# A change to a kernel

A Trainium2 kernel in raw Bass. Each change is traced through the code before it is run; then its result is given, and at the end why.

## The inputs

From the reference program:

~~~python
D_MODEL = 1024
BATCH = 1
SEQ = 512
DEPTH = 1
PLE_DIM = 256
HEAD_DIM = 64
D_CONF = 3 * D_MODEL // 8
D_SHORT = 3 * D_MODEL // 8
D_POOL = D_MODEL - D_CONF - D_SHORT
D_IN = 2 * D_CONF + 3 * D_SHORT + D_POOL
IN_SPLITS = tuple(int(v) for v in np.cumsum([D_CONF, D_CONF, D_SHORT, D_SHORT, D_SHORT]))
CONF_KERNEL = 31
SHORT_KERNEL = 3
POOL_WINDOWS = (2, 4, 8, 16)
N_POOL_GROUPS = len(POOL_WINDOWS)
POOL_GROUP = D_POOL // N_POOL_GROUPS
N_EXPERTS = 32
TOP_K = 4
D_EXPERT = D_MODEL
SWIGLU_LIMIT = 7.0
SWIGLU_ALPHA = 1.702
MOE_BLOCK = 128
LN_EPS = 1e-5
DEEPNORM_ALPHA = float((2 * DEPTH) ** 0.25)
DEEPNORM_BETA = float((8 * DEPTH) ** -0.25)
ATTN_WIDTH = D_MODEL // 2
ATTN_HEADS = 8
ATTN_HEAD_DIM = ATTN_WIDTH // ATTN_HEADS
DILATED_PAIRS = ((128, 1), (512, 4), (2048, 16))
ATTN_BLOCK = 128
ROPE_THETA = 10000.0
HGRN_WIDTH = D_MODEL - ATTN_WIDTH
HGRN_EXPAND = 128
HGRN_HEADS = HGRN_WIDTH // HGRN_EXPAND
HGRN_CHUNK = 16
NORM_EPS = 1e-6
def setup_inputs(seed=0):
    out = dict(first_inputs(seed))
    for name, value in second_inputs(seed + 1).items():
        if name != "x":
            out[name + "_2"] = value
    return out
def setup_inputs(seed=0):
    import zlib
    import numpy as np
    out = dict(_drawn_inputs(seed))
    spreads = {}
    factors = {'conv_a_b': 2.698,
     'ln_a_b': 3.908,
     'router_b': 2.71,
     'b_gate_up': 7.932,
     'b_down': 5.238,
     'norm1_w_2': 4.296,
     'hgrn_norm_w_2': 6.846,
     'norm2_w_2': 13.47,
     'final_norm_w_2': 7.444}
    for name, (base, spread) in spreads.items():
        noise = np.random.default_rng([zlib.crc32(name.encode()), seed]).standard_normal(out[name].shape)
        drawn = base * np.exp(spread * noise) if base else spread * noise
        out[name] = __import__('jax').numpy.asarray(drawn.astype(out[name].dtype))
    for name, factor in factors.items():
        out[name] = (out[name] * factor).astype(out[name].dtype)
    return out
~~~

## The kernel

This version passes the check below. Parts that the changes do not touch are left out, as marked.

~~~python
from contextlib import ExitStack
import numpy as np
import concourse.bass as bass
from concourse import mybir
ALU = mybir.AluOpType
ACT = mybir.ActivationFunctionType
AX = mybir.AxisListType
F32 = mybir.dt.float32
F32R = mybir.dt.float32r
I32 = mybir.dt.int32
U32 = mybir.dt.uint32
P = 128
S = 512
# ... lines 14 to 22 left out
E = 32
TOPK = 4
# ... lines 25 to 30 left out
CAP = 96
BLOCKS = (S * TOPK + E * (CAP - 1)) // CAP
TABLE = BLOCKS + 4
LEAST_BLOCKS = -(-S * TOPK // CAP)
MAX_PER_EXPERT = -(-S // CAP)
META = 64
NB_META = 57
META_T = META - 1
META_LAST = META - 2
CHUNKS = 2
ROUNDS = 3
GU_PIECES = 8
PIECES = 12
ORDER = [0, 1, 10, 11, 2, 3, 4, 5, 6, 7, 8, 9]
PLACE = [ORDER.index(i) for i in range(PIECES)]
# ... lines 46 to 66 left out
CH = 4096
# ... lines 68 to 83 left out
for _name, _n in (("conv_a_w", NC_T * CONV_A), ("conv_a_b", NC_T), ("ln_a_g", NC_T), ("ln_a_b", NC_T),
                  ("conv_b_w", NC_T * CONV_B), ("pool_scale", 2), ("ln1_g", KT), ("ln1_b", KT),
                  ("norm1", KT), ("norm2", KT), ("hg_norm", HG_HEADS), ("lb", 2 * HG_HEADS),
                  ("eps", 2), ("expert", 1)):
# ... lines 88 to 99 left out
    def wait(self, but=0):
        self.eng.wait_ge(self.sem, self.base + self.n - but)
def build(nc, a):
    ctx = ExitStack()
    with ctx:
# ... lines 105 to 109 left out
        with ExitStack() as alias:
            ring_r = [alias.enter_context(nc.sbuf_tensor(f"ring_r{n}", [P, w], F32R)) for n, w in enumerate(parts)]
# ... lines 112 to 124 left out
        meta = sb("meta", [1, META], I32)
        small = sb("small", [P, 128])
        bank = [ctx.enter_context(nc.psum_tensor(f"bank{i}", [P, 512], F32)) for i in range(8)]
# ... lines 128 to 131 left out
        def ring_at(at, n, of=None):
# ... lines 133 to 140 left out
        ones = cst[:, P:2 * P]
        before = cst[:, 2 * P:3 * P]
        xT = v(0, KT * S).rearrange("p (k t) -> p k t", k=KT)
        x_hi = ring_at(5 * CH, KT * S, ring_r).rearrange("p (k t) -> p k t", k=KT)
        x_lo = ring_at(4 * CH, KT * S, ring_r).rearrange("p (k t) -> p k t", k=KT)
# ... lines 146 to 158 left out
        AV, AG, CG, BV, BG, PL = [0, 2, 4], [1, 3, 5], [6, 8, 10], [7, 9, 11], [14, 15, 16], [12, 13]
# ... lines 160 to 186 left out
        bias_wide = v(12288, 4 * 512)
        bias_row = v(4096, 4 * 512)[CAP:CAP + 1, :]
# ... lines 189 to 198 left out
        raw_w = [ring_at(n * HW, HW) for n in range(PIECES)]
        w_lo = [ring_at(n * HW, HW, ring_r) for n in range(PIECES)]
# ... lines 201 to 252 left out
        on = c2[:, 2 * S:6 * S].rearrange("p (j c) -> p j c", j=TT)
# ... lines 254 to 277 left out
        names = """xT_in consts_in xtok_in start_in ln_rows_in late_in table_zeroed h_out scattered y_out z_ready z_evac
            pads_ready conv_ready sq_ready mean_ready var_ready std_ready ln_a_ready sgl_ready pool_in_ready
            pool_ready short_ready zhi_done zlo_done lgT_ready pool_out_ready mixT_ready mix_ready mix_evac v1_ready s1_ready hn_ready hT_done_a
            hT_done_v hnT_ready h_ready router_ready mask_ready pos_ready e_ready meta_ready dest_ready
            gm_ready gT_ready GT_ready bdn_parts pleg_ready plep_ready ple_parts ple_evac bdn_ready bdn_done idx_in sum_begun
            idx_kept tok_kept rows_in bias_in bias_spread seeded hi_done lo_done used gate_done
            sig_done act_ready xt_ready x_hi x_lo turned act_hi act_lo y_copied row_sel_ready sums_ready c2_in s2_ready x2_ready ss_ready
# ... lines 285 to 292 left out
        raw_in = [sem(f"raw_in{n}") for n in range(PIECES)]
# ... lines 294 to 305 left out
        def after(b, s):
            return b * PIECES + (s + 1)
# ... lines 308 to 323 left out
        def out_rows(eng, n):
            q = 2 - n
            eng.wait_ge(chunk_in[q], 16 * (PRE_SLOT.count(q) + len(range(q, HALVES, RING2)) + 1))
            return slot(q).rearrange("p (k c) -> p k c", k=KT)
        def bdn_bank(g):
            return bank[3] if g == 6 else bank[5 * (g % 2)]
        def xt_bank(b, q):
            return bank[6 + q] if isinstance(b, int) and b == 0 else bank[4 + q]
        def ffn_used(f):
            return 2 * f + 2 if f < FFN_T else 2 * FFN_T + (f - FFN_T) + 1
        block = ctx.enter_context(nc.Block())
        @block.sync
        def _(sp):
            x_rows = a["xT"].rearrange("p (k t) -> p k t", k=KT)
            sp.dma_start(xT[:, 0:2, :], x_rows[:, 0:2, :]).then_inc(s["start_in"], 16)
            sp.dma_start(slot(0)[:, 0:CH // 4], a["wd"][0, :, 0:CH // 4]).then_inc(s["start_in"], 16)
            sp.dma_start(xT[:, 2:KT, :], x_rows[:, 2:KT, :]).then_inc(s["xT_in"], 16)
            sp.dma_start(slot(0)[:, CH // 4:CH // 2], a["wd"][0, :, CH // 4:CH // 2]).then_inc(s["xT_in"], 16)
            sp.dma_start(slot(0)[:, CH // 2:CH], a["wd"][0, :, CH // 2:CH]).then_inc(chunk_in[0], 16)
            for n in range(1, PRE):
                if n == 2:
                    sp.wait_ge(s["consts_in"], 16 * 9)
                if n in pre_used:
                    sp.wait_ge(s[pre_used[n][0]], pre_used[n][1])
                sp.dma_start(slot(PRE_SLOT[n])[:, 0:chunk_cols(n)], a["wd"][n, :, 0:chunk_cols(n)])\
                  .then_inc(chunk_in[PRE_SLOT[n]], 16)
            sp.wait_ge(s["meta_ready"], 3)
            T = sp.value_load(meta[0:1, META_T:META_T + 1], min_val=LEAST_BLOCKS, max_val=BLOCKS)
# ... lines 352 to 360 stand in the diff
                    elif i == 6:
                        sp.wait_ge(s["plep_ready"], 2 * TT)
                    elif i == 7:
                        sp.wait_ge(s["bdn_ready"], 2 * TT)
                    elif i == 8:
# ... lines 366 to 371 stand in the diff
            sp.dma_start(rowvec[:, D:2 * D], a["rows"][3:4, :].broadcast_to([P, D])).then_inc(s["ln_rows_in"], 16)
            def more_loads(b):
                with sp.If(b[0] < T):
                    block_loads(b[0], False)
                    if b[1:]:
                        more_loads(b[1:])
            with sp.Fori(1, BLOCKS, ROUNDS) as b:
                more_loads([b + q for q in range(ROUNDS)])
            for n in range(HALVES):
                if n < RING2:
                    sp.wait_ge(s["used"], last * PIECES + (PLACE[2 * n + 1] + 1))
                else:
                    sp.wait_ge(s[post_used[n - RING2][0]], post_used[n - RING2][1])
                sp.dma_start(p_raw[n % RING2], a["wp"][n]).then_inc(chunk_in[n % RING2], 16)
                if n == 1:
                    sp.wait_ge(s["y_out"], last * 16)
                    for i in range(TT):
                        sp.dma_start(acc[:, i, :], sum_dram[i * P:(i + 1) * P, :]).then_inc(sum_in[i], 16)
                if n == 2:
                    sp.wait_ge(s["used"], last * PIECES + (PLACE[7] + 1))
                    sp.dma_start(token_row[0:CAP, :], a["tokens"].broadcast_to([CAP, S])).then_inc(s["late_in"], 16)
                    sp.dma_start(c2[:, S:4 * S], a["c2"]).then_inc(s["c2_in"], 16)
                    sp.dma_start(lmask, a["lmask"].rearrange("p (l s) -> p l s", l=8)).then_inc(s["c2_in"], 16)
            for n in range(2):
                sp.wait_ge(s["vt_ready"], 4 + 4 * n)
                sp.dma_start(slot(2 - n), a["wo"][n]).then_inc(chunk_in[2 - n], 16)
            for f in range(FFN_HALVES):
                if f == 0:
                    sp.wait_ge(s["vt_ready"], 8)
                elif f == 2:
                    sp.wait_ge(s["sc_done"], HEADS * TT)
                    sp.wait_ge(s["oT_ready"], TT)
                elif f >= FRAW:
# ... lines 405 to 418 left out
        def _(pool):
# ... lines 420 to 425 left out
            pool.dma_start(slot_dram.rearrange("(p n) o -> p (n o)", p=CAP).bitcast(I32), a["table0"]).then_inc(s["table_zeroed"], 16)
            pool.wait_ge(s["ln_rows_in"], 32)
            for i in range(TT):
                pool.wait_ge(s["hn_ready"], TT)
                pool.tensor_tensor(acc[:, i, :], hn[:, i, :], rowvec[:, 0:D], ALU.mult).then_inc(s["h_ready"], 1)
                pool.wait_ge(s["h_ready"], 2 * i + 1)
                pool.tensor_tensor(acc[:, i, :], acc[:, i, :], rowvec[:, D:2 * D], ALU.add).then_inc(s["h_ready"], 1)
                pool.wait_ge(s["h_ready"], 2 * i + 2)
                pool.dma_start(h_dram[i * P:(i + 1) * P, :], acc[:, i, :]).then_inc(s["h_out"], 16)
            pool.wait_ge(s["table_zeroed"], 16)
            pool.wait_ge(s["dest_ready"], 1)
            for i in range(TT):
                for k in range(TOPK):
                    c = i * TOPK + k
                    pool.indirect_dma_start(slot_dram, bass.IndirectOffsetOnAxis(ap=dest[:, c:c + 1], axis=0),
                                            pairs[:, 4 * c:4 * c + 4], None).then_inc(s["scattered"], 16)
            pool.wait_ge(s["scattered"], 16 * TT * TOPK)
            pool.dma_start(places_row, slot_dram.rearrange("(p n) o -> p (n o)", p=CAP)).then_inc(s["idx_in"], 16)
            pool.wait_ge(s["idx_in"], 16)
            pool.wait_ge(s["h_out"], 16 * TT)
            pool.wait_ge(s["meta_ready"], 3)
            T = pool.value_load(meta[0:1, META_T:META_T + 1], min_val=LEAST_BLOCKS, max_val=BLOCKS)
            def wait_counted(name, value):
                pool.wait_ge(s[name], value)
                pool.sem_inc(s["pool_waited"], 1)
            def gather(b):
                pool.tensor_copy(idx_tok[0:CAP, :], places[0:CAP, bass.ds(b, 1), 1]).then_inc(s["tok_kept"], 1)
                wait_counted("tok_kept", b + 1)
# ... lines 454 to 464 stand in the diff
            def rows_out(b):
                wait_counted("y_copied", b * 2 + 2)
                wait_counted("idx_kept", b * 2 + 2)
                pool.indirect_dma_start(sum_dram, bass.IndirectOffsetOnAxis(ap=idx_row[0:CAP, :], axis=0),
                                        y_sb[0:CAP, :], None, bounds_check=S + CAP - 1, compute_op=ALU.add)\
# ... lines 470 to 479 stand in the diff
                keep_rows(b)
            gather(0)
            for i in range(TT):
                if i == TT - 1:
                    pool.wait_ge(s["pleg_ready"], 2 * TT)
                    step(pool.memset(spare_cols.bitcast(F32), 0.0))
                if i == 0:
                    wait_counted("rows_in", 16)
                    spread_bias(0, True)
                pool.wait_ge(s["bdn_done"], 2 * i + 2)
                pool.dma_start(sum_dram[i * P:(i + 1) * P, :], acc[:, i, :]).then_inc(s["sum_begun"], 16)
            block_pool(0, True)
            pool.wait_ge(s["sum_begun"], 16 * TT)
            def more_pool(b):
                with pool.If(b[0] < T):
                    block_pool(b[0], False)
                    if b[1:]:
                        more_pool(b[1:])
            with pool.Fori(1, BLOCKS, ROUNDS) as b:
                more_pool([b + q for q in range(ROUNDS)])
            def head_queries(h):
                lo = (h % 2) * DH
                other = DH - lo
                if h < 2:
                    pool.wait_ge(s["rot_done"], 1 if h == 0 else 8)
                    step(pool.memset(q_only[h][other:other + DH, :], 0.0))
                else:
                    pool.wait_ge(s["sc_ready"], TT * (h - 1))
# ... lines 508 to 511 left out
        def _(act):
# ... lines 513 to 522 left out
            def z_hi(c):
                chunk(act, c)
                act.activation(zw_hi[c], zw_raw[c], ACT.Copy).then_inc(s["zhi_done"], 1)
            act.wait_ge(s["xT_in"], 32)
            act.activation(x_hi[:, 0:KT // 2, :], xT[:, 0:KT // 2, :], ACT.Copy).then_inc(s["zhi_done"], 1)
            act.activation(x_hi[:, KT // 2:KT, :], xT[:, KT // 2:KT, :], ACT.Copy).then_inc(s["zhi_done"], 1)
            z_hi(1)
            for j in range(17):
# ... lines 531 to 534 left out
                act.activation(dst, bank[j % 4][:, :], ACT.Sigmoid if j in AG else ACT.Copy).then_inc(s["z_evac"], 1)
# ... lines 536 to 541 left out
            for rows in WO_ROWS:
                for n in range(2):
                    chunk(act, 5 + n)
                    act.activation(wo_hi[n][:, rows], wo_raw[n][:, rows], ACT.Copy).then_inc(s["zhi_done"], 1)
            def mix_hi(k):
                act.activation(mixT_hi[k], mixT[k], ACT.Copy).then_inc(s["zhi_done"], 1)
# ... lines 548 to 551 left out
            act.activation(rs_a, bank[5][:, :], ACT.Sqrt, bias=eps_ln, scale=1.0 / C_CONF).then_inc(s["std_ready"], 1)
            for i in range(2):
                act.wait_ge(s["pool_out_ready"], i + 1)
                act.activation(z[:, PL[i], :], bank[6 + i][:, :], ACT.Copy, scale=pcol("pool_scale", i))\
# ... lines 556 to 565 left out
            for i in range(TT):
                act.wait_ge(s["v1_ready"], i + 1)
                act.activation(rstd[:, i:i + 1], mva[:, i, 1:2], ACT.Sqrt, bias=eps_ln).then_inc(s["s1_ready"], 1)
# ... lines 569 to 571 left out
            for k in range(0, KT, 2):
                act.wait_ge(s["hnT_ready"], k + 1)
                act.activation(hT[:, k, :], bank[k][:, :], ACT.Identity, bias=pcol("ln1_b", k), scale=pcol("ln1_g", k))\
                   .then_inc(s["hT_done_a"], 1)
            act.wait_ge(s["router_ready"], 1)
            act.activation(lgT[0:E, :], bank[0][0:E, :], ACT.Copy).then_inc(s["lgT_ready"], 1)
            act.wait_ge(s["e_ready"], 1)
            act.activation(gate[:, :, :], gate[:, :, :], ACT.Exp).then_inc(s["e_ready"], 1)
            def split_hi(b, s_, first=False, end=None):
                landed(act, b, s_)
                if end is not None:
                    act.wait_ge(s["used"], after(end, PIECES + s_ - 4))
                elif not first or s_ >= 8:
                    act.wait_ge(s["used"], after(b, s_ - 4))
                elif s_ == 1:
                    act.wait_ge(s["plep_ready"], 2 * TT)
                    act.wait_ge(s["ple_evac"], 6)
                elif s_ == 4:
                    act.wait_ge(s["bdn_ready"], 2 * TT)
                elif s_ == 5:
                    act.wait_ge(s["ple_evac"], 2 * TT)
                elif s_ == 6:
                    act.wait_ge(s["used"], after(0, 1))
                elif s_ == 7:
                    act.wait_ge(s["used"], after(0, 4))
                act.activation(w_hi[pair(first, s_)], raw_w[ORDER[s_]], ACT.Copy)\
                   .then_inc(s["hi_done"], counted(first or end is not None, s_))
            def ple_gate(g):
                act.wait_ge(s["pleg_ready"], g + 1)
                if g >= 4:
                    act.wait_ge(s["ple_evac"], g - 3)
                act.activation(sgate[g % 4], bank[1 + g % 2][:, :], ACT.Sigmoid)
                act.wait_ge(s["plep_ready"], g + 1)
                act.activation(pproj[g % 4], bank[3 + g % 2][:, :], ACT.Copy).then_inc(s["ple_parts"], 1)
            act.wait_ge(s["h_ready"], 2 * TT)
            act.wait_ge(s["hnT_ready"], KT)
            def gathered_hi(b):
                act.wait_ge(s["xt_ready"], b + 1)
                for q in range(2):
# ... lines 611 to 620 stand in the diff
                if g == 2:
                    act.wait_ge(s["gT_ready"], 1)
                    act.activation(GT, bank[6][:, :], ACT.Copy).then_inc(s["GT_ready"], 1)
# ... lines 624 to 632 stand in the diff
                   .then_inc(s["sig_done"], 1)
            def turned_hi(b, c):
                act.wait_ge(s["turned"], b * CHUNKS + (c + 1))
# ... lines 636 to 657 stand in the diff
                for n in range(2):
                    act.activation(y_sb[0:CAP, n * 512:(n + 1) * 512], bank[6 + n][0:CAP, :], ACT.Copy,
                                   scale=gate_cur[0:CAP, :]).then_inc(s["y_copied"], 1)
            def first_chunk(b, first=False):
                sigmoids(b, 0)
                split_hi(b, 9, first)
# ... lines 664 to 670 stand in the diff
            for s_ in range(6, 9):
                split_hi(0, s_, True)
            first_chunk(0, True)
            def half_hi(h):
                half_in(act, h)
                act.activation(p_hi[h % RING2], p_raw[h % RING2], ACT.Copy).then_inc(s["fhi_done"], 1)
            def block_act(b):
# ... lines 678 to 685 stand in the diff
                seeds(b, 1)
                for s_ in range(4, 8):
                    split_hi(b, s_)
                outputs(b - 1)
                split_hi(b, 8)
                first_chunk(b)
            def rest_act(b):
                sigmoids(last, 1)
                split_hi(b, 2, end=last)
                turned_hi(last, 1)
                split_hi(b, 3, end=last)
                half_hi(0)
                half_hi(1)
                outputs(last)
            def more_act(b):
                with act.If(b[0] < T):
                    block_act(b[0])
                    if b[1:]:
                        more_act(b[1:])
            with act.Fori(1, BLOCKS + 1, ROUNDS) as b:
                with act.If(b <= T):
                    more_act([b + q for q in range(ROUNDS)])
                    with act.If(T < b + ROUNDS):
                        rest_act(T)
            def deviation(i):
                act.wait_ge(s["v1_ready"], TT + i + 1)
                act.activation(rstd[:, i:i + 1], mva[:, i, 1:2], ACT.Sqrt, bias=eps_ln).then_inc(s["s2_ready"], 1)
            def mean_square(i):
# ... lines 714 to 716 left out
                act.activation(rstd[:, 4 + i:5 + i], rstd[:, 4 + i:5 + i], ACT.Sqrt, bias=eps_rms, scale=1.0 / D)\
                   .then_inc(s["ss_ready"], 1)
            def normed(i):
                act.wait_ge(s["x2_ready"], X2_ROOT[i])
                act.activation(un[:, i, :], h2[:, i, :], ACT.Copy, scale=rstd[:, 4 + i:5 + i]).then_inc(s["un_ready"], 1)
# ... lines 722 to 731 left out
            for k in range(KT):
                act.wait_ge(s["unT_ready"], k + 1)
                act.activation(uT_hi[:, k, :], bank[k][:, :], ACT.Copy, scale=pcol("norm1", k)).then_inc(s["uT_done_a"], 1)
# ... lines 735 to 737 left out
            for j in range(20):
# ... lines 739 to 741 left out
                elif j < 8:
                    act.activation(hF[:, (j - 4) * S:(j - 3) * S], bank[j % 2][:, :], ACT.Sigmoid).then_inc(s["hsig_ready"], 1)
                elif j < 12:
                    act.activation(hG[:, j - 8, :], bank[j % 2][:, :], ACT.Sigmoid).then_inc(s["hsig_ready"], 1)
                else:
# ... lines 747 to 749 left out
                    act.activation(raw[:, m % 2, :], bank[j % 2][:, :], ACT.Copy).then_inc(s["p_evac"], 1)
# ... lines 751 to 756 left out
            def vt_out(g):
# ... lines 758 to 760 left out
                act.activation(v_tok[:, g, :] if g < 4 else i_tok[:, g - 4, :], bank[6 + g % 2][:, :], ACT.Copy)\
                   .then_inc(s["vt_evac"], 1)
            def probs_out(u):
# ... lines 764 to 767 left out
                act.activation(pTa[i], bank[2 + u % 2][:, 0:(i + 1) * P], ACT.Copy).then_inc(s["pt_evac"], 1)
            def head_out(h):
                act.wait_ge(s["pv_ready"], TT * (h + 1))
                lo = (h % 2) * DH
                act.activation(mix_att[lo:lo + DH, h // 2, :], bank[4 + h % 2][lo:lo + DH, :], ACT.Copy)\
                   .then_inc(s["pv_evac"], 1)
            def hgrn_evac(j):
# ... lines 775 to 777 left out
                act.activation(on[:, j, :], bank[6 + j % 2][:, :], ACT.Copy)
# ... lines 779 to 782 left out
            def exps(u):
# ... lines 784 to 787 left out
                act.activation(ex[i], sc[i], ACT.Exp, bias=att_s[:, i:i + 1], scale=-1.0,
                               accum_out=att_s[:, AHEAD + i:AHEAD + i + 1]).then_inc(s["e2_ready"], 1)
            def wo_part_hi(q, n):
                out_rows(act, n)
                act.activation(wo2_hi[n][q], wo2_raw[n][:, wo_rows[q]], ACT.Copy).then_inc(s["fhi_done"], 1)
            def head_pair_hi(k):
                act.wait_ge(s["pv_evac"], 2 * k + 2)
                act.activation(mixed_hi[k], mixed[k], ACT.Copy).then_inc(s["fhi_done"], 1)
# ... lines 796 to 801 left out
            for u in range(HEADS * TT):
# ... lines 803 to 818 left out
                elif u in WO_AT[2:4]:
                    head_pair_hi(WO_AT.index(u) - 2)
            act.wait_ge(s["o_evac"], TT)
            act.activation(hms, hms, ACT.Sqrt, bias=eps_rms, scale=1.0 / P).then_inc(s["ostd_ready"], 1)
# ... lines 823 to 827 left out
            for j in range(TT):
                act.wait_ge(s["hmix_ready"], j + 1)
                act.activation(hg_hi[:, :, j * P:(j + 1) * P], mix_hg[:, :, j * P:(j + 1) * P], ACT.Copy).then_inc(s["fhi_done"], 1)
            def ffn_hi(f):
# ... lines 832 to 834 left out
                elif f >= 1:
                    act.wait_ge(s["o2_ready"], 2 * TT)
                act.activation(f_hi[f % FPAIRS], fraw_w[f % FRAW], ACT.Copy).then_inc(s["fhi_done"], 1)
            def tile_hi(k):
# ... lines 839 to 841 left out
                act.activation(kt_hi[:, k % 4, :], fact[:, k, :], ACT.Copy).then_inc(s["kt_hi"], 1)
            ffn_hi(0)
            for i in range(TT):
# ... lines 845 to 847 left out
                act.activation(rstd[:, i:i + 1], rstd[:, i:i + 1], ACT.Sqrt, bias=eps_rms, scale=1.0 / D)\
                   .then_inc(s["ss_ready"], 1)
            for k in range(KT):
                act.wait_ge(s["unT_ready"], KT + k + 1)
                act.activation(u2T_hi[:, k, :], bank[k][:, :], ACT.Copy, scale=pcol("norm2", k)).then_inc(s["u2T_hi"], 1)
# ... lines 853 to 870 left out
            for i in range(TT - 1):
# ... lines 872 to 874 left out
                mean_root(i, 2 * i + 1, bias=eps_rms)
# ... lines 876 to 881 left out
            mean_root(i, 2 * i + 2, bias=rstd[:, 1:2])
        @block.tensor
        def _(pe):
# ... lines 885 to 889 left out
            def product(out, x_hi, x_lo, w_hi, w_lo, start, stop):
                pe.matmul(out, x_hi, w_hi, start=start, stop=False, skip_group_check=True)
                pe.matmul(out, x_hi, w_lo, start=False, stop=False, skip_group_check=True)
                return pe.matmul(out, x_lo, w_hi, start=False, stop=stop, skip_group_check=True)
# ... lines 894 to 908 left out
            def z_tile(j):
# ... lines 910 to 914 left out
                for k in range(KT):
                    ins = product(bank[j % 4][:, :], hi[:, k, at:at + P], lo[:, k, at:at + P], x_hi[:, k, :], x_lo[:, k, :],
# ... lines 917 to 929 left out
            accumulate(bank[4][:, :], [(ones, z[:, t, :]) for t in AV]).then_inc(s["asum_ready"], 1)
# ... lines 931 to 936 left out
            accumulate(bank[5][:, :], [(ones, z[:, t, :]) for t in AG]).then_inc(s["var_ready"], 1)
# ... lines 938 to 1004 left out
            for i in range(TT):
                accumulate(bank[5][:, i * E:(i + 1) * E],
                           [(ones, mask[:, j, :]) for j in range(i)] + [(before, mask[:, i, :])])
            accumulate(bank[5][:, TT * E:(TT + 1) * E], [(ones, mask[:, j, :]) for j in range(TT)])\
                .then_inc(s["pos_ready"], 1)
            ple(1)
            pe.wait_ge(s["gm_ready"], 2)
            for i in range(TT):
                ins = pe.transpose(bank[6][:, i * P:(i + 1) * P], gates[:, i, :, :].rearrange("p r e -> p (r e)"), ident)
            ins.then_inc(s["gT_ready"], 1)
            def gathered(b):
                pe.wait_ge(s["rows_in"], b * 16 + 16)
                for k in range(KT):
                    ins = pe.transpose(xt_bank(b, k // 4)[:, (k % 4) * CAP:(k % 4 + 1) * CAP],
                                       xg[0:CAP, k * P:(k + 1) * P], ident[0:CAP, 0:CAP])
                ins.then_inc(s["xt_ready"], 1)
            def bias_down(g):
                i, n = divmod(g, 2)
                if g >= 2:
                    pe.wait_ge(s["bdn_done"], g - 1)
                else:
                    pe.wait_ge(s["meta_ready"], 1)
                if g == 6:
                    pe.wait_ge(s["ple_parts"], 2 * TT - 1)
                pe.matmul(bdn_bank(g)[:, :], GT[:, i * P:(i + 1) * P], bdn_parts[:, n * 512:(n + 1) * 512],
                          start=True, stop=True).then_inc(s["bdn_ready"], 1)
            ple(2)
            ple(3)
            pe.wait_ge(s["GT_ready"], 3)
            pe.wait_ge(s["bdn_parts"], 2)
            for g in range(4, 2 * TT):
# ... lines 1036 to 1050 stand in the diff
                for r in range(4):
                    ins = pe.transpose(bank[4 + c][:, r * CAP:(r + 1) * CAP],
                                       act_sb[c][0:CAP, r * P:(r + 1) * P], ident[0:CAP, 0:CAP])
                ins.then_inc(s["turned"], 1)
            def gate_up(b, s_, first=False):
                i = ORDER[s_]
                c, at = divmod(i, 4)
                pe.wait_ge(s["lo_done"], after(b, s_))
                hi, lo = (w.rearrange("p (k h n) -> p k h n", k=2, h=2) for w in (w_hi[pair(first, s_)], w_lo[i]))
                for q in range(2):
                    k = 2 * at + q
                    for h in range(2):
                        ins = product(bank[2 * c + h][:, :], xT_hi[:, k, :], xT_lo[:, k, :],
                                      hi[:, q, h, :], lo[:, q, h, :], False, k == KT - 1)
                        if k == KT - 1 and h == 0:
                            ins.then_inc(s["gate_done"], 1)
                ins.then_inc(s["used"], counted(first, s_))
            def down(b, s_, edge=False):
                i = ORDER[s_]
                d = i - GU_PIECES
                pe.wait_ge(s["lo_done"], after(b, s_))
                hi, lo = (w.rearrange("p (r c) -> p r c", r=2) for w in (w_hi[s_ % PAIRS], w_lo[i]))
                for r in range(2):
                    k = 2 * d + r
                    for n in range(2):
                        ins = product(bank[6 + n][:, :], actT_hi[:, k, :], actT_lo[:, k, :],
                                      hi[:, r, n * 512:(n + 1) * 512], lo[:, r, n * 512:(n + 1) * 512],
                                      k == 0, k == KT - 1)
                ins.then_inc(s["used"], counted(edge, s_))
            def rest_of_down(b, last=False):
                pe.wait_ge(s["act_lo"], b * CHUNKS)
                down(b, 2, last)
                down(b, 3)
            def block_pe(b, first):
                pe.wait_ge(s["x_lo"], b + 1)
                if first:
                    pe.wait_ge(s["pool_steps"], 4)
                pe.wait_ge(s["seeded"], b * CHUNKS + 1)
# ... lines 1089 to 1096 left out
                if first:
                    pe.wait_ge(s["ple_parts"], 2 * TT)
                    pe.wait_ge(s["bdn_done"], 2 * TT)
                pe.wait_ge(s["seeded"], b * CHUNKS + 2)
# ... lines 1101 to 1105 left out
                pe.wait_ge(s["act_lo"], b * CHUNKS + 1)
# ... lines 1107 to 1131 left out
            def more_pe(b):
                with pe.If(b[0] < T):
# ... lines 1134 to 1136 left out
            with pe.Fori(1, BLOCKS + 1, ROUNDS) as b:
                with pe.If(b <= T):
                    more_pe([b + q for q in range(ROUNDS)])
                    with pe.If(T < b + ROUNDS):
                        sum_begun(0)
                        turn(last, 1)
                        rest_of_down(T, True)
                        token_sums(T)
# ... lines 1145 to 1151 left out
            def p_tile(j):
# ... lines 1153 to 1156 left out
                elif 6 <= j < 10:
                    pe.wait_ge(s["hsig_ready"], j - 1)
                elif 10 <= j < 14:
                    pe.wait_ge(s["p_evac_v"], j - 5)
                elif j >= 14:
# ... lines 1162 to 1169 left out
            def level(n):
# ... lines 1171 to 1175 left out
                for h in range(HG_HEADS):
# ... lines 1177 to 1182 left out
                    elif n == TILE_LEVELS + 1:
# ... lines 1184 to 1254 left out
            def w_out(g, first, last):
                i, n = divmod(g, 2)
                w = out_rows(pe, n)
                for k in range(first, last):
# ... lines 1259 to 1266 left out
                if last == KT:
# ... lines 1268 to 1291 left out
            for g in range(2, 5):
                if g == 2:
                    pe.wait_ge(s["pt_evac"], HEADS * TT)
                elif g == 4:
# ... lines 1296 to 1357 left out
        def _(dve):
# ... lines 1359 to 1362 left out
            for q in range(2):
                half = slice(q * KT // 2, (q + 1) * KT // 2)
                dve.wait_ge(s["zhi_done"], q + 1)
                dve.tensor_tensor(x_lo[:, half, :], xT[:, half, :], x_hi[:, half, :].bitcast(F32), ALU.subtract)\
# ... lines 1367 to 1503 left out
            step(dve.tensor_tensor_scan(end, ones[:, 0:E], nblk, 0.0, ALU.mult, ALU.add))
# ... lines 1505 to 1523 left out
            dve.tensor_copy(meta[0:1, 0:NB_META], metaf[0:1, 0:NB_META]).then_inc(s["meta_ready"], 1)
            step(dve.tensor_scalar(metaf[0:1, META_LAST:META_LAST + 1], end[0:1, E - 1:E], -1.0, None, ALU.add))
            dve.tensor_copy(meta[0:1, META_LAST:META_LAST + 1], metaf[0:1, META_LAST:META_LAST + 1])\
               .then_inc(s["meta_ready"], 1)
            dve.tensor_copy(meta[0:1, META_T:META], end[0:1, E - 1:E]).then_inc(s["meta_ready"], 1)
# ... lines 1529 to 1533 left out
                rows = slice(r * E, (r + 1) * E)
                dve.tensor_tensor(GT[rows, :], bank[6][rows, :], GT[rows, :].bitcast(F32), ALU.subtract).then_inc(s["GT_ready"], 1)
            def split_lo(b, s_, edge=False, first=False):
                i = ORDER[s_]
                dve.wait_ge(s["hi_done"], after(b, s_))
                dve.tensor_tensor(w_lo[i], raw_w[i], w_hi[pair(first, s_)].bitcast(F32), ALU.subtract)\
                   .then_inc(s["lo_done"], counted(edge, s_))
            dve.wait_ge(s["h_out"], 16 * TT)
            def gathered_lo(b):
                dve.wait_ge(s["x_hi"], b + 1)
                for q in range(2):
                    ins = dve.tensor_tensor(xT_lo[:, 4 * q:4 * q + 4, 0:CAP],
                                            xt_bank(b, q)[:, 0:4 * CAP].rearrange("p (k s) -> p k s", k=4),
                                            xT_hi[:, 4 * q:4 * q + 4, 0:CAP].bitcast(F32), ALU.subtract)
                ins.then_inc(s["x_lo"], 1)
            def gated(g):
                i, n = divmod(g, 2)
                part = acc[:, i, n * 512:(n + 1) * 512]
                dve.wait_ge(s["ple_parts"], g + 1)
                dve.tensor_tensor(plet, sgate[g % 4], pproj[g % 4], ALU.mult).then_inc(s["ple_evac"], 1)
                dve.wait_ge(s["ple_evac"], g + 1)
                dve.wait_ge(s["h_ready"], 2 * i + 2)
                step(dve.scalar_tensor_tensor(part, part, ALPHA, plet, ALU.mult, ALU.add))
            def biased(g):
                part = acc[:, g // 2, g % 2 * 512:(g % 2 + 1) * 512]
                dve.wait_ge(s["bdn_ready"], g + 1)
                dve.tensor_tensor(part, part, bdn_bank(g)[:, :], ALU.add).then_inc(s["bdn_done"], 1)
            for g in range(4):
# ... lines 1562 to 1576 stand in the diff
                                  bank[4 + c][:, 0:4 * CAP].rearrange("p (k s) -> p k s", k=4),
                                  actT_hi[:, 4 * c:4 * c + 4, 0:CAP].bitcast(F32), ALU.subtract)\
                   .then_inc(s["act_lo"], 1)
            def activations(b, c):
                own = Steps(dve, s["moe_dve"], b * (2 * CHUNKS) + 2 * c)
                up, sig = up_sb[0:CAP, :], sig_sb[0:CAP, :]
                dve.wait_ge(s["used"], after(b, 5 + 4 * c))
                own.mark(dve.tensor_scalar(up, bank[2 * c + 1][0:CAP, :], 1.0 - LIMIT, 1.0 + LIMIT, ALU.max, ALU.min))
                dve.wait_ge(s["sig_done"], b * CHUNKS + (c + 1))
                own(dve.tensor_tensor(sig, bank[2 * c][0:CAP, :], sig, ALU.mult))
                dve.scalar_tensor_tensor(act_sb[c][0:CAP, :], sig, TOP_GATE, up, ALU.min, ALU.mult)\
                   .then_inc(s["act_ready"], 1)
            def first_chunk(b, first=False):
                activations(b, 0)
                split_lo(b, 9, first, first)
                split_lo(b, 10, first, first)
                turned_lo(b, 0)
                split_lo(b, 11, first, first)
            split_lo(0, 1, True, True)
            for s_ in range(4, 9):
                split_lo(0, s_, True, True)
            first_chunk(0, True)
            def block_dve(b):
                split_lo(b, 0)
                gathered_lo(b)
                activations(b - 1, 1)
                split_lo(b, 1)
                split_lo(b, 2)
# ... lines 1605 to 1608 left out
            def rest_dve(b):
                activations(last, 1)
                split_lo(b, 2, True)
                turned_lo(last, 1)
                split_lo(b, 3)
            def more_dve(b):
                with dve.If(b[0] < T):
# ... lines 1616 to 1618 left out
            with dve.Fori(1, BLOCKS + 1, ROUNDS) as b:
                with dve.If(b <= T):
                    more_dve([b + q for q in range(ROUNDS)])
                    with dve.If(T < b + ROUNDS):
                        rest_dve(T)
# ... lines 1624 to 1656 left out
            dve.wait_ge(s["idx_kept"], T * 2)
# ... lines 1658 to 1665 left out
            second_norm(1)
            combine(2)
            first_root(1).then_inc(s["x2_ready"], 1)
            combine(3)
            second_norm(2)
            second_norm(3)
            first_rms(2)
            first_rms(3)
            for k in range(KT):
                dve.wait_ge(s["uT_done_a"], k + 1)
                dve.scalar_tensor_tensor(uT_lo[k], bank[k][:, :], pcol("norm1", k), uT_hi[:, k, :].bitcast(F32),
                                         ALU.mult, ALU.subtract).then_inc(s["uT_done_v"], 1)
            half_lo(2)
            H4 = HG_HEADS
            l0, l1 = par[:, PAR["lb"]:PAR["lb"] + H4], par[:, PAR["lb"] + H4:PAR["lb"] + 2 * H4]
            e0, e1, top, lb, lb1 = (small[:, n * H4:(n + 1) * H4] for n in range(5))
            step(dve.tensor_tensor(top, l0, l1, ALU.max))
            step(dve.tensor_tensor(e0, l0, top, ALU.subtract))
            dve.tensor_tensor(e1, l1, top, ALU.subtract).then_inc(s["lb_ready"], 1)
            dve.wait_ge(s["lb_ready"], 2)
            step(dve.tensor_tensor(top, e0, e1, ALU.add))
            step(dve.reciprocal(top, top))
            step(dve.tensor_tensor(lb, e0, top, ALU.mult))
            step(dve.tensor_tensor(lb1, e1, top, ALU.mult))
            for j in range(4):
                part = hQ[:, j * S:(j + 1) * S]
                dve.wait_ge(s["hsig_ready"], j + 1)
                dve.tensor_tensor(part, part, bank[j % 2][:, :], ALU.mult).then_inc(s["p_evac_v"], 1)
# ... lines 1694 to 1699 stand in the diff
                step(dve.tensor_scalar(part, part, lb1[:, j:j + 1], lb[:, j:j + 1], ALU.mult, ALU.add))
                ins = dve.tensor_scalar(hK[:, j * S:(j + 1) * S], part, -1.0, 1.0, ALU.mult, ALU.add)
                if j == 3:
                    ins.then_inc(s["fK_ready"], 1)
                if j % 2 == 0:
                    half_lo(4 + j // 2)
            def rotate(m):
                dve.wait_ge(s["p_evac"], m + 1)
                if m == 0:
                    dve.wait_ge(s["c2_in"], 32)
                step.mark(dve.tensor_tensor(qkT[:, m, :], raw[:, m % 2, :], cosT, ALU.mult))
                dve.wait_ge(swap_in[m % 2], 64 * (m // 2 + 1))
                step(dve.tensor_tensor(swp[:, m % 2, :], swp[:, m % 2, :], sinT, ALU.mult))
                dve.tensor_tensor(qkT[:, m, :], qkT[:, m, :], swp[:, m % 2, :], ALU.add).then_inc(s["rot_done"], 1)
            for n in range(LEVELS + 1):
                dve.wait_ge(s["lv_ready"], n + 1)
                if n == 0:
                    dve.wait_ge(s["fK_ready"], 1)
                    dve.tensor_tensor(hQ, hQ, hF, ALU.mult).then_inc(s["lv_upd"], 1)
                    dve.wait_ge(s["c2_in"], 32)
                elif n < LEVELS:
                    L = 1 << (n - 1)
                    qv = hQ.rearrange("p (n a l) -> p n a l", a=2, l=L)
                    kv = hK.rearrange("p (n a l) -> p n a l", a=2, l=L)
                    tv = tot[n - 1].rearrange("p (n a) -> p n a", a=2)
                    N = HG_HEADS * S // (2 * L)
                    dve.wait_ge(s["lv_upd"], n)
                    step.mark(dve.tensor_tensor(tot[n], tv[:, :, 0], tv[:, :, 1], ALU.mult))
# ... lines 1728 to 1732 left out
                for h in range(HG_HEADS):
# ... lines 1734 to 1738 left out
                    elif n == TILE_LEVELS + 1:
# ... lines 1740 to 1781 left out
            for u in range(HEADS * TT):
# ... lines 1783 to 1790 left out
                elif u - 1 in WO_AT[2:4]:
# ... lines 1792 to 1874 left out
def constants():
# ... lines 1876 to 1878 left out
    c["cst"] = np.concatenate([np.eye(P), np.ones((P, P)), p[:, None] < p[None, :]], axis=1).astype(f)
    t = np.arange(S)
    windows = np.repeat([[2, 4], [8, 16]], P // 2, axis=1).reshape(2, P)
    c["invcnt"] = (1.0 / np.minimum(t[None, None, :] + 1, windows.T[:, :, None])).astype(f).reshape(P, 2 * S)
# ... lines 1883 to 1889 left out
    c["expert"] = np.where(p < 2 * E, p % E, -1).astype(f)[:, None]
# ... lines 1891 to 1906 left out
def kernel(**inputs):
# ... lines 1908 to 1931 left out
    gu = x["w_gate_up"][0].reshape(E, 4, 2, P, 2, CHUNKS, 512)
# ... lines 1933 to 1945 left out
    arrays["par"] = np.concatenate(
        [per_channel(x["conv_a_w"][0]), per_channel(x["conv_a_b"]), per_channel(x["ln_a_g"]), per_channel(x["ln_a_b"]),
# ... lines 1948 to 1950 left out
         np.tile(np.array([[LN_EPS, NORM_EPS]], np.float32), (P, 1)), c.pop("expert")], axis=1)
# ... lines 1952 to 1962 left out
    bgu = np.zeros((P, 4 * 512), np.float32)
    bgu[0:E] = bgu[E:2 * E] = x["b_gate_up"][0].reshape(E, 2, CHUNKS, 512).transpose(0, 2, 1, 3).reshape(E, -1)
    arrays["bgu"] = bgu
# ... lines 1966 to 1976 left out
~~~

## The check

Each version is built for the chip and then run in the instruction-level simulator with its race detector on. The run must end, and the outputs must be finite and agree with the reference within bounds. A version can fail by a data race, a semaphore race, a deadlock, NaN or inf, wrong values, a read of memory that it has not written, or a refusal by the build. The simulator fills memory that was never written with NaN and refuses most reads of bytes that still belong to an earlier tile.

## Change 1, to the kernel above

~~~diff
--- before.py
+++ after.py
@@ -352,9 +352,8 @@
             last = sp.value_load(meta[0:1, META_LAST:META_LAST + 1], min_val=LEAST_BLOCKS - 1, max_val=BLOCKS - 1)
             def block_loads(b, first):
                 expert = sp.value_load(meta[0:1, bass.ts(b, 1)], min_val=0, max_val=E - 1)
-                if not first:
-                    sp.wait_ge(s["bias_spread"], b)
-                sp.dma_start(bias_row, a["bgu"][bass.ts(expert, 1), :]).then_inc(s["bias_in"], 16)
+                if first:
+                    sp.dma_start(bias_row, a["bgu"][bass.ts(expert, 1), :]).then_inc(s["bias_in"], 16)
                 for i in range(PIECES):
                     if not first:
                         sp.wait_ge(s["used"], after(b, PLACE[i]) if i >= 10 else after(b - 1, PLACE[i]))
@@ -366,6 +365,10 @@
                         sp.wait_ge(s["pleg_ready"], 2 * TT)
                     sp.dma_start(raw_w[i], a["wmoe"][bass.ts(expert, 1), i].rearrange("o p n -> (o p) n"))\
                       .then_inc(raw_in[i], 16)
+                    if i == (PIECES - 1 if first else 3):
+                        following = sp.value_load(meta[0:1, bass.ds(b + 1, 1)], min_val=0, max_val=E - 1)
+                        sp.wait_ge(s["bias_spread"], b + 1)
+                        sp.dma_start(bias_row, a["bgu"][bass.ts(following, 1), :]).then_inc(s["bias_in"], 16)
             block_loads(0, True)
             sp.wait_ge(s["h_ready"], 2 * TT)
             sp.dma_start(rowvec[:, 0:D], a["rows"][2:3, :].broadcast_to([P, D])).then_inc(s["ln_rows_in"], 16)
@@ -454,11 +457,12 @@
                 pool.indirect_dma_start(xg[0:CAP, :], None, h_dram,
                                         bass.IndirectOffsetOnAxis(ap=idx_tok[0:CAP, :], axis=0))\
                     .then_inc(s["rows_in"], 16)
-            def spread_bias(b, first):
+            def spread_bias(b, first=False):
                 wait_counted("bias_in", b * 16 + 16)
                 if not first:
                     wait_counted("seeded", b * CHUNKS)
                 pool.partition_broadcast(bias_wide, bias_row).then_inc(s["bias_spread"], 1)
+                wait_counted("bias_spread", b + 1)
             def keep_rows(b):
                 pool.tensor_copy(idx_row[0:CAP, :], places[0:CAP, bass.ds(b, 1), 0]).then_inc(s["idx_kept"], 1)
                 pool.tensor_copy(gate_cur[0:CAP, :], places[0:CAP, bass.ds(b, 1), 2].bitcast(F32)).then_inc(s["idx_kept"], 1)
@@ -470,10 +474,10 @@
                     .then_inc(s["y_out"], 16)
             def block_pool(b, first):
                 wait_counted("rows_in", b * 16 + 16)
-                if not first:
-                    spread_bias(b, first)
                 wait_counted("xt_ready", b + 1)
                 gather(b + 1)
+                wait_counted("rows_in", b * 16 + 32)
+                spread_bias(b + 1)
                 if not first:
                     rows_out(b - 1)
                     wait_counted("y_out", b * 16)
@@ -611,10 +615,30 @@
                     ins = act.activation(xT_hi[:, 4 * q:4 * q + 4, 0:CAP],
                                          xt_bank(b, q)[:, 0:4 * CAP].rearrange("p (k s) -> p k s", k=4), ACT.Copy)
                 ins.then_inc(s["x_hi"], 1)
+            def seeds(b, c, first=False):
+                if c == 0:
+                    act.wait_ge(s["bias_spread"], b + 1)
+                    if first:
+                        act.wait_ge(s["bdn_done"], 5)
+                    else:
+                        act.wait_ge(s["act_ready"], b * CHUNKS - 1)
+                elif first:
+                    act.wait_ge(s["bdn_done"], 7)
+                else:
+                    act.wait_ge(s["act_ready"], b * CHUNKS)
+                for h in range(2):
+                    q = 2 * c + h
+                    ins = act.activation(bank[q][:, :], bias_wide[:, q * 512:(q + 1) * 512], ACT.Identity if h else ACT.Copy,
+                                         **(dict(bias=ones[:, 0:1]) if h else {}))
+                ins.then_inc(s["seeded"], 1)
             for g in range(2 * TT):
                 if g == 2 * TT - 1:
+                    act.wait_ge(s["meta_ready"], 3)
+                    T = act.value_load(meta[0:1, META_T:META_T + 1], min_val=LEAST_BLOCKS, max_val=BLOCKS)
+                    last = act.value_load(meta[0:1, META_LAST:META_LAST + 1], min_val=LEAST_BLOCKS - 1, max_val=BLOCKS - 1)
                     act.wait_ge(s["pleg_ready"], 2 * TT)
                     gathered_hi(0)
+                    seeds(0, 0, True)
                 ple_gate(g)
                 if g == 2 * TT - 2:
                     split_hi(0, 0, True)
@@ -624,9 +648,6 @@
                 if g == 0:
                     act.wait_ge(s["late_in"], 32)
                     act.activation(bdn_parts, bdn, ACT.Copy).then_inc(s["bdn_parts"], 1)
-            act.wait_ge(s["meta_ready"], 3)
-            T = act.value_load(meta[0:1, META_T:META_T + 1], min_val=LEAST_BLOCKS, max_val=BLOCKS)
-            last = act.value_load(meta[0:1, META_LAST:META_LAST + 1], min_val=LEAST_BLOCKS - 1, max_val=BLOCKS - 1)
             def sigmoids(b, c):
                 act.wait_ge(s["gate_done"], b * CHUNKS + (c + 1))
                 act.activation(sig_sb[0:CAP, :], bank[2 * c][0:CAP, :], ACT.Sigmoid, scale=SW_ALPHA)\
@@ -636,22 +657,6 @@
                 act.activation(actT_hi[:, 4 * c:4 * c + 4, 0:CAP],
                                bank[4 + c][:, 0:4 * CAP].rearrange("p (k s) -> p k s", k=4), ACT.Copy)\
                    .then_inc(s["act_hi"], 1)
-            def seeds(b, c, first=False):
-                if c == 0:
-                    act.wait_ge(s["bias_spread"], b + 1)
-                    if first:
-                        act.wait_ge(s["bdn_done"], 5)
-                    else:
-                        act.wait_ge(s["x_lo"], b + 1)
-                elif first:
-                    act.wait_ge(s["bdn_done"], 7)
-                else:
-                    act.wait_ge(s["act_ready"], b * CHUNKS)
-                for h in range(2):
-                    q = 2 * c + h
-                    ins = act.activation(bank[q][:, :], bias_wide[:, q * 512:(q + 1) * 512], ACT.Identity if h else ACT.Copy,
-                                         **(dict(bias=ones[:, 0:1]) if h else {}))
-                ins.then_inc(s["seeded"], 1)
             def outputs(b):
                 act.wait_ge(s["used"], after(b + 1, 3))
                 act.wait_ge(s["idx_kept"], b * 2 + 2)
@@ -664,7 +669,6 @@
                 split_hi(b, 10, first)
                 turned_hi(b, 0)
                 split_hi(b, 11, first)
-            seeds(0, 0, True)
             for s_ in (1, 4, 5):
                 split_hi(0, s_, True)
             seeds(0, 1, True)
@@ -678,8 +682,8 @@
                 split_hi(b, 0)
                 sigmoids(b - 1, 1)
                 gathered_hi(b)
+                seeds(b, 0)
                 split_hi(b, 1)
-                seeds(b, 0)
                 split_hi(b, 2)
                 turned_hi(b - 1, 1)
                 split_hi(b, 3)
@@ -1036,15 +1040,15 @@
                 if g < 2 * TT - 1:
                     ple(g)
                 else:
+                    pe.wait_ge(s["meta_ready"], 3)
+                    T = pe.value_load(meta[0:1, META_T:META_T + 1], min_val=LEAST_BLOCKS, max_val=BLOCKS)
+                    last = pe.value_load(meta[0:1, META_LAST:META_LAST + 1], min_val=LEAST_BLOCKS - 1, max_val=BLOCKS - 1)
                     ple_gate(g)
                     ple_proj(g)
                 if g == 2 * TT - 2:
                     gathered(0)
                 bias_down(2 * g - 8)
                 bias_down(2 * g - 7)
-            pe.wait_ge(s["meta_ready"], 3)
-            T = pe.value_load(meta[0:1, META_T:META_T + 1], min_val=LEAST_BLOCKS, max_val=BLOCKS)
-            last = pe.value_load(meta[0:1, META_LAST:META_LAST + 1], min_val=LEAST_BLOCKS - 1, max_val=BLOCKS - 1)
             pe.wait_ge(s["ple_parts"], 2 * TT - 1)
             def turn(b, c):
                 pe.wait_ge(s["act_ready"], b * CHUNKS + (c + 1))
@@ -1562,15 +1566,15 @@
                 gated(g)
             for g in range(4, 2 * TT):
                 if g == 2 * TT - 1:
+                    dve.wait_ge(s["meta_ready"], 3)
+                    T = dve.value_load(meta[0:1, META_T:META_T + 1], min_val=LEAST_BLOCKS, max_val=BLOCKS)
+                    last = dve.value_load(meta[0:1, META_LAST:META_LAST + 1], min_val=LEAST_BLOCKS - 1, max_val=BLOCKS - 1)
                     gathered_lo(0)
                 gated(g)
                 if g == 2 * TT - 2:
                     split_lo(0, 0, True, True)
                 biased(2 * g - 8)
                 biased(2 * g - 7)
-            dve.wait_ge(s["meta_ready"], 3)
-            T = dve.value_load(meta[0:1, META_T:META_T + 1], min_val=LEAST_BLOCKS, max_val=BLOCKS)
-            last = dve.value_load(meta[0:1, META_LAST:META_LAST + 1], min_val=LEAST_BLOCKS - 1, max_val=BLOCKS - 1)
             def turned_lo(b, c):
                 dve.wait_ge(s["act_hi"], b * CHUNKS + (c + 1))
                 dve.tensor_tensor(actT_lo[:, 4 * c:4 * c + 4, 0:CAP],
@@ -1694,6 +1698,7 @@
                 if j == 2:
                     half_lo(3)
             step.mark(dve.memset(AT, 0.0))
+            dve.wait_ge(s["bias_spread"], T + 1)
             for j in range(4):
                 part = hF[:, j * S:(j + 1) * S]
                 dve.wait_ge(s["hsig_ready"], 5 + j)
~~~

### Trace

1. The hunks in order.
- SP `block_loads`: the `bias_row` load at the top stays only for `first`. A new load follows piece 11 (first) or piece 3 (others), with expert `meta[b + 1]`, wait `bias_spread >= b + 1`, increment `bias_in`.
- Pool `spread_bias`: ends with `wait_counted("bias_spread", b + 1)`.
- Pool `block_pool(b)`: spreads for `b + 1` after `gather(b + 1)` and `rows_in >= 16b + 32`, before `rows_out(b - 1)` and `keep_rows(b)`.
- ACT `seeds`: moved up. For `c == 0` the wait `x_lo >= b + 1` becomes `act_ready >= 2b - 1`. `seeds(0, 0, True)` now runs before `ple_gate(7)`; `T` and `last` load earlier.
- ACT `block_act`: `seeds(b, 0)` precedes `split_hi(b, 1)`.
- PE and DVE: `T` and `last` load inside the `g == 7` trip.
- DVE: new wait `bias_spread >= T + 1` after the `AT` memset.

2. Constants. TT = 4, CHUNKS = 2, BLOCKS = (2048 + 32·95) // 96 = 53, LEAST_BLOCKS = 22. ORDER gives PLACE[0..11] = 0, 1, 4, 5, 6, 7, 8, 9, 10, 11, 2, 3. `after(b, s) = 12b + s + 1`.

3. Counts. `bias_in`: two loads in block 0 (values 16, 32), one per block 1..T-1, so the load for block n brings 16n + 16, which `spread_bias(n)` waits for. Each load waits for the spread that consumed the load before it, so one load is in flight at a time. The Trainium skill, "DMA: Bandwidth & Descriptors", warns that two DMAs in flight on one semaphore can meet a wait early; the line `sp.wait_ge(s["bias_spread"], b + 1)` excludes that here. `bias_spread` reaches T + 1 (spreads 0..T), matching the DVE wait. `rows_in >= 16b + 32` is met by `gather(b + 1)` just issued.

4. Is `meta[b + 1]` written and in range? The largest index is T ≤ 53, and the copy writes `meta[0:1, 0:NB_META]` with 57 entries, before `meta_ready` reaches 3. The value at index T comes from `metaf`, computed in lines left out, so its range cannot be read.

5. Can `seeds(0, 0, True)` overwrite bank 0 or 1 too early? It writes both banks.
- Bank 0: `bdn_bank(g)` is bank 0 for g = 0, 2, 4; `bdn_done >= 5` covers the read in `biased(4)`.
- Bank 1: `ple_gate(g)` reads `bank[1 + g % 2]`. Gate 6 is read earlier on ACT, and gate 7 sits in bank 2. `pleg_ready >= 8` precedes the seeds, so PE's gate writes are complete.
- The sigmoid of `ple_gate(6)` carries no increment of its own. The next ACT instruction increments `ple_parts` to 7; PE waits for 7 in `bias_down(6)`, which does not feed `bdn_done >= 5`. ACT did wait on `hi_done`-free paths only, so this read and the seed write rest on the ACT queue, which the Trainium skill, "PSUM — Partial Sum Buffer", states is strict FIFO. This is a write after a read, three activations later.

6. Can the early seed block the engines? It needs `bdn_done >= 5`. DVE trip g = 6 runs `gated(6)` (needs `ple_parts >= 7`, given before the seed), `split_lo(0, 0)` (ACT's `split_hi(0, 0)` also earlier), then `biased(4)`, needing `bias_down(4)`, which PE issues in trip g = 6 after `gathered(0)`. It also needs `bias_spread >= 1`: pool does `spread_bias(0, True)` at i = 0 after `rows_in >= 16`, independent of ACT's seed and later work. Nothing that the seed waits for depends on ACT's `ple_gate(7)`.

7. Does `seeds(b, 0)` for b ≥ 1 still follow the readers of banks 0 and 1? `act_ready >= 2b - 1` is set by the last instruction of `activations(b - 1, 0)`, after DVE's reads of both banks; PE's writes are covered by that function's `used` wait. For b = 1 the value 1 comes from `first_chunk(0, True)`. The dropped `x_lo` wait guarded `xt_bank`, banks 4 and 5, which seeds never write.

8. Is `bias_wide` ordered? `spread_bias(b + 1)` waits `seeded >= 2b + 2`, after both `seeds(b, 0)` and `seeds(b, 1)` read it. `seeds(b + 1, 0)` waits `bias_spread >= b + 2`. Both directions close on those lines.

9. Does the later position of `rows_out` make a cycle? `block_pool(b)` now stalls on `seeded >= 2b + 2` before `rows_out(b - 1)` and `keep_rows(b)`. In `block_act(b)`, `seeds(b, 1)` precedes `outputs(b - 1)`. `outputs(b - 1)` needs `idx_kept >= 2b`, from `keep_rows(b - 1)` in the earlier pool block; one further line of `outputs` is left out, and `rows_out(b - 2)` also lies in the earlier pool block. `rows_out(b - 1)` needs `y_copied` from `outputs(b - 1)`, which comes after `seeds(b, 1)`. The order is consistent.

10. Does SP close a cycle?
- Block 0: after piece 11 it waits `bias_spread >= 1`, given in the pool's opening loop. `block_pool(0)` waits `bias_in >= 32` and `seeded >= 2`; `seeds(0, 1)` needs `bdn_done >= 7` and splits of pieces 1, 2, 3, all from SP's block 0.
- Block 1: pieces 0..3 wait `used` of block 0, then `bias_spread >= 2` from `block_pool(0)`, which needs only block 0 work. Pieces 10 and 11 of loads(0) feed `split_hi(1, 2)` and `(1, 3)` before `seeds(1, 1)`, and are issued already.
- Block b: spread b needs `seeds(b - 1, 1)` and the load at piece 3 of loads(b - 1). Neither needs pieces 4 onward of loads(b).
- `xt_ready >= b + 1` needs `gathered(b)`, needing `gather(b)` from `block_pool(b - 1)`, issued before its spread.
- Last block: `spread_bias(T)` needs `seeded >= 2T` and `bias_in >= 16T + 16`, both reached.

11. Does the extra spread T collide with later users? It writes `bias_wide` (`v(12288, 2048)`) and reads `bias_row` (`v(4096, 2048)`, partition 96) after `seeds(T - 1, 1)`. The pool then waits for its completion and runs `rows_out(T - 2)`, raising `y_out` to 16·last; SP's `acc` reloads wait that value, so they and whatever follows on SP come after it. `rows_out(T - 1)` and `keep_rows(T - 1)` follow too, and DVE waits `idx_kept >= T * 2` before its later work. The `p_raw` loads at n = 0, 1 precede that wait, but target ring slots. The views that alias these columns are left out. For T ≥ 22, `last * 16` is always reached through that pool path.

12. Does `bias_row` share bytes with the gather? If `xg` lies in the same columns it uses partitions 0..95, and `bias_row` is partition 96. The wait `rows_in >= 16b + 32` also puts the gather ahead of the broadcast.

13. The moved `value_load`s follow `meta_ready >= 3`, raised by DVE before its `gated` loop; PE already passed `GT_ready >= 3`. The names `T` and `last` stay in function scope. No space grows.

14. Weighing. Counts agree, no cycle appears, and each moved access has a closing wait. The riskiest new access is the surplus spread T into `bias_wide`, closed by `wait_counted("bias_spread", b + 1)` ahead of `rows_out` and `keep_rows`. Next come the bank 1 seed, resting on ACT queue order, and the unseen value `meta[T]`. The forecast is a pass.

Verdict before the run: it passes the check (chance of passing: 66 in 100).

### Result

The version passed the check. It also gave the right result on a Trainium2 chip.

## Why change 1 passed

A near version failed with a data race:

~~~text
RaceCondition: Serialization hazard (Pool instruction with Q7 core 0 reading SBUF partitions 96-111 then Pool instruction with Q7 core 6 reading SBUF partitions 96-111): the earlier instruction is Pool instruction #56 and engine Pool is only synchronized with Pool instructions through #54 when the current instruction issues; two Q7 cores both reading, or both writing, the same 16 SBUF partitions at the same time can corrupt data and hang the Pool engine (seen on trn2 hardware). Make the Pool engine wait for the earlier instruction's completion before it issues the current one.
Earlier instruction:
[cut]
~~~

From that version to this one:

~~~diff
--- before.py
+++ after.py
@@ -463,4 +463,5 @@
                     wait_counted("seeded", b * CHUNKS)
                 pool.partition_broadcast(bias_wide, bias_row).then_inc(s["bias_spread"], 1)
+                wait_counted("bias_spread", b + 1)
             def keep_rows(b):
                 pool.tensor_copy(idx_row[0:CAP, :], places[0:CAP, bass.ds(b, 1), 0]).then_inc(s["idx_kept"], 1)
~~~

The weak place is the pool queue after `pool.partition_broadcast(bias_wide, bias_row)`. `bias_row` is partition 96 (CAP), and the message has Q7 core 0 reading partitions 96-111, so instruction #56 is likely this broadcast.

The rule comes from the message: two Q7 cores must not both read the same 16 partitions without a completion wait. The Trainium skill, "GPSIMD Engine Reference", states that consecutive Pool instructions are no barrier.

The change places `spread_bias(b + 1)` directly before `rows_out(b - 1)` and `keep_rows(b)`. The waits of `rows_out`, `y_copied` and `idx_kept` at 2b, come from work that does not depend on spread b + 1. The later instruction is cut from the message; it is likely the `indirect_dma_start` in `rows_out`, though why core 6 reads there is not printed. The added `wait_counted("bias_spread", b + 1)` holds the pool until the broadcast completes.

In the kernel before the change, `gather` followed the spread. Its `wait_counted("tok_kept", b + 1)` likely did the ordering, and `y_copied` came after `seeds` had waited on `bias_spread`. The near version on a chip: not run.

The trace in hindsight. Right line, wrong cause: steps 11 and 14 valued `wait_counted("bias_spread", b + 1)` for ordering spread T against later users of `bias_wide`. The Q7 partition hazard was never raised.

Step 5, "three activations later": the bank 1 seed is the sixth activation after that sigmoid. Step 5, "rest on the ACT queue": `gated(6)` waits `ple_parts >= 7` before `biased(4)` raises `bdn_done` to 5, so semaphores order the pair. Step 7, the `x_lo` wait "guarded `xt_bank`": it also followed `activations(b - 1, 0)` on DVE, covering banks 0 and 1.

Step 9, "one further line of `outputs` is left out": no line is missing, since the diff and the lines after it print `outputs` whole. Step 11, "`rows_out(T - 1)` and `keep_rows(T - 1)` follow too": `block_pool(b)` calls `rows_out(b - 1)`, so the last call printed is `rows_out(T - 2)`, and only `keep_rows(T - 1)` follows it.

Steps 4, 11 and 12 rested on left-out lines. The pass settles `meta[T]` and the aliasing for these inputs.

To carry over. When a `partition_broadcast` moves within the pool queue, list the Pool instructions that follow it, indirect DMAs included, and check that a wait on its completion or an explicit drain precedes each one in which another Q7 core reads the same 16 partitions that a core of the broadcast reads, or writes the same 16 that one writes, even when they share no bytes with it.
